# A change to a kernel

A Trainium2 kernel in raw Bass. Each change is traced through the code before it is run; then its result is given, and at the end why.

## The inputs

From the reference program:

~~~python
D_MODEL = 1024
BATCH = 1
SEQ = 1024
DEPTH = 1
N_META = 16
D_MIX = D_MODEL
LRU_WIDTH = D_MIX // 2
LRU_HEADS = 8
LRU_HEAD_DIM = LRU_WIDTH // LRU_HEADS
LRU_CONV = 4
LRU_C = 8.0
MLA_HEADS = 8
QK_NOPE = 64
QK_ROPE = 32
QK_DIM = QK_NOPE + QK_ROPE
V_DIM = (D_MIX - LRU_WIDTH) // MLA_HEADS
Q_LORA = 256
KV_LORA = 128
ROPE_THETA = 10000.0
Q_BLOCK = 128
D_FF = 2816
FFN_CONV = 3
EPS = 1e-6
NEG_INF = -1e30
IN_COLS = 2 * LRU_WIDTH + Q_LORA + KV_LORA + QK_ROPE
kernel_name = "hymba_rglru_mla_convglu_encoder"
_drawn_inputs = setup_inputs
def setup_inputs(seed: int = 0) -> dict:
    key = jax.random.key(seed)
    ks = jax.random.split(key, 32)
    f32 = jnp.float32
    def nrm(k, shape, fan_in):
        return jax.random.normal(k, shape, f32) * (fan_in ** -0.5)
    def gain(k, shape):
        return 1.0 + 0.02 * jax.random.normal(k, shape, f32)
    L = DEPTH
    a0 = jax.random.uniform(ks[10], (L, 2, LRU_WIDTH), f32, 0.9, 0.999)
    return {
        "x": jax.random.normal(ks[0], (BATCH, SEQ, D_MODEL), f32),
        "meta_tokens": jax.random.normal(ks[1], (N_META, D_MODEL), f32),
        "norm_mix_g": gain(ks[2], (L, D_MODEL)),
        "w_in": nrm(ks[3], (L, D_MODEL, IN_COLS), D_MODEL),
        "conv_lru_w": nrm(ks[4], (L, LRU_CONV, LRU_WIDTH), LRU_CONV),
        "conv_lru_b": 0.01 * jax.random.normal(ks[5], (L, LRU_WIDTH), f32),
        "lru_w_a": nrm(ks[6], (L, 2, LRU_HEADS, LRU_HEAD_DIM, LRU_HEAD_DIM), LRU_HEAD_DIM),
        "lru_b_a": 0.1 * jax.random.normal(ks[7], (L, 2, LRU_WIDTH), f32),
        "lru_w_x": nrm(ks[8], (L, 2, LRU_HEADS, LRU_HEAD_DIM, LRU_HEAD_DIM), LRU_HEAD_DIM),
        "lru_b_x": 0.1 * jax.random.normal(ks[9], (L, 2, LRU_WIDTH), f32),
        "lru_lambda": jnp.log(a0) - jnp.log1p(-a0),
        "lru_gate_g": gain(ks[11], (L, LRU_WIDTH)),
        "q_latent_g": gain(ks[12], (L, Q_LORA)),
        "w_uq": nrm(ks[13], (L, Q_LORA, MLA_HEADS * QK_DIM), Q_LORA),
        "kv_latent_g": gain(ks[14], (L, KV_LORA)),
        "w_ukv": nrm(ks[15], (L, KV_LORA, MLA_HEADS * (QK_NOPE + V_DIM)), KV_LORA),
        "q_norm_g": gain(ks[16], (L, QK_DIM)),
        "k_norm_g": gain(ks[17], (L, QK_DIM)),
        "mla_out_g": gain(ks[18], (L, MLA_HEADS * V_DIM)),
        "w_out": nrm(ks[19], (L, D_MIX, D_MODEL), D_MIX),
        "norm_ffn_g": gain(ks[20], (L, D_MODEL)),
        "w_ffn_up": nrm(ks[21], (L, D_MODEL, 2 * D_FF), D_MODEL),
        "conv_ffn_w": nrm(ks[22], (L, FFN_CONV, D_FF), FFN_CONV),
        "conv_ffn_b": 0.01 * jax.random.normal(ks[23], (L, D_FF), f32),
        "w_ffn_down": nrm(ks[24], (L, D_FF, D_MODEL), D_FF),
    }
def setup_inputs(seed=0):
    import zlib
    import numpy as np
    out = dict(_drawn_inputs(seed))
    spreads = {}
    factors = {'lru_b_a': 4.846,
     'lru_b_x': 3.138,
     'lru_gate_g': 5.191,
     'q_latent_g': 5.53,
     'kv_latent_g': 3.043,
     'q_norm_g': 5.045,
     'k_norm_g': 5.48,
     'mla_out_g': 5.512,
     'norm_ffn_g': 5.176,
     'conv_ffn_b': 8.0}
    for name, (base, spread) in spreads.items():
        noise = np.random.default_rng([zlib.crc32(name.encode()), seed]).standard_normal(out[name].shape)
        drawn = base * np.exp(spread * noise) if base else spread * noise
        out[name] = __import__('jax').numpy.asarray(drawn.astype(out[name].dtype))
    for name, factor in factors.items():
        out[name] = (out[name] * factor).astype(out[name].dtype)
    return out
~~~

## The kernel

This version passes the check below. Parts that the changes do not touch are left out, as marked.

~~~python
from contextlib import ExitStack
import numpy as np
import concourse.bass as bass
from concourse import mybir
F32 = mybir.dt.float32
F32R = mybir.dt.float32r
ACT = mybir.ActivationFunctionType
ALU = mybir.AluOpType
AX = mybir.AxisListType
P = 128
D = 1024
KD = D // P
META = 16
SEQ = 1024
T = META + SEQ
XT = SEQ // P
NT = XT + 1
# ... lines 18 to 21 left out
HEADS = 8
NOPE, ROPE = 64, 32
QK = NOPE + ROPE
VD = 64
QL, KVL = 256, 128
FF = 2816
NFF = FF // P
EPS = 1e-6
CH = [(0, 348), (348, 346), (694, 346)]
WORD = 4
def token_rows(i):
    return (P, META + P * i) if i < XT else (META, 0)
# ... lines 34 to 40 stand in the diff
class Place:
    BASE = 16512
    def __init__(self, nc):
        self.nc = nc
    def __call__(self, name, at, shape, dtype=F32, parts=P):
        words = int(np.prod(shape))
# ... lines 47 to 53 left out
def f32(ap):
    return ap.bitcast(F32)
def chain(eng, sem):
    n = [0]
    def link(ins):
        n[0] += 1
        ins.then_inc(sem, 1)
        eng.wait_ge(sem, n[0])
    return link
def split_products(nc, out, w_h, w_l, x_h, x_l, first, last):
    nc.tensor.matmul(out, w_h, x_h, start=first, stop=False)
    nc.tensor.matmul(out, w_h, x_l, start=False, stop=False)
    return nc.tensor.matmul(out, w_l, x_h, start=False, stop=last)
# ... lines 67 to 71 left out
    at = M_SMALL
# ... lines 73 to 81 left out
def mix_phase(nc, place, con, yl, cq, kpe_fm, psum, dram, sem):
    at = M_A
# ... lines 84 to 98 left out
    X = [place(f"lru_x{d}", at + T * (4 + d), (T,)) for d in range(2)]
    S = [place(f"lru_s{d}", at + T * (6 + d), (T,)) for d in range(2)]
# ... lines 101 to 105 left out
    par = con["par"]
# ... lines 107 to 114 left out
    for kind, f in order:
# ... lines 116 to 123 left out
    def bank(u):
        return psum[at_unit[u] % 8]
# ... lines 126 to 136 left out
        kind, f = tiles[n]
        eng.wait_ge(sem["unit_done"], at_unit[(kind, f, 2)] + 1)
    with nc.Block() as block:
        @block.sync
        def _(sp):
            sp.dma_start(par, dram["par"]).then_inc(sem["par_in"], 16)
# ... lines 143 to 162 left out
            for n, name in enumerate(["ident", "gqk", "rope_c", "rope_s"]):
                sp.dma_start(con[name], dram[name]).then_inc(sem["con_in"], 16)
# ... lines 165 to 167 left out
        def _(pool):
            link = chain(pool, sem["pool_link"])
            nc.gpsimd.memset(con["ones"], 1.0).then_inc(sem["ones"], 1)
            nc.gpsimd.memset(xpad[:, 0:2], 0.0).then_inc(sem["pads"], 1)
            nc.gpsimd.memset(xpad[:, T + 2:T + 3], 0.0).then_inc(sem["pads"], 1)
            def split_w(n):
# ... lines 174 to 179 left out
                nc.gpsimd.tensor_tensor(w_l[n % 2][:, :, 0:cols], raw, f32(w_h[n % 2][:, :, 0:cols]),
                                        ALU.subtract).then_inc(sem["w_split"], 1)
# ... lines 182 to 219 left out
        def _(act):
# ... lines 221 to 230 left out
            nc.scalar.activation(con["lam_t"][:, 1, :], con["lam_t"][:, 0, :], ACT.Exp, scale=-1.0).then_inc(sem["lam_e"], 1)
# ... lines 232 to 261 left out
        def _(dve):
            link = chain(dve, sem["dve_link"])
            dve.wait_ge(sem["par_in"], 16)
            for k in range(KD):
# ... lines 266 to 272 left out
                else:
                    dve.wait_ge(sem["x_acc"], k)
                    nc.vector.tensor_tensor(acc, acc, sq[k % 2], ALU.add).then_inc(sem["x_acc"], 1)
            link(nc.vector.tensor_scalar(con["hb"], par[:, COLS["gate_b"]:COLS["gate_b"] + 4 * LF], 0.5, None, ALU.mult))
            lt = con["lam_t"]
# ... lines 278 to 293 left out
            nc.vector.tensor_scalar(con["sp4n"], s, -LRU_C / 2, None, ALU.mult).then_inc(sem["lam_done"], 1)
            def variance(c):
                c0, cn = CH[c]
                wait_unit(dve, ("s", 0, c))
                nc.vector.tensor_scalar(rb[:, c0:c0 + cn], bank(("s", 0, c))[:, 0:cn], 1.0 / D, EPS,
                                        ALU.mult, ALU.add).then_inc(sem["unit_read_dve"], 1)
# ... lines 300 to 328 left out
            def recurrence(f):
# ... lines 330 to 335 left out
                for d in range(2):
# ... lines 337 to 339 left out
                    if d == 0:
                        nc.vector.tensor_tensor_scan(S[0], A[0], X[0], 0.0, ALU.mult, ALU.add).then_inc(sem["scanned"], 1)
                    else:
                        nc.vector.tensor_tensor_scan(S[1][:, ::-1], A[1][:, ::-1], X[1][:, ::-1], 0.0,
                                                     ALU.mult, ALU.add).then_inc(sem["scanned"], 1)
# ... lines 345 to 374 left out
        def _(pe):
# ... lines 376 to 392 left out
            for kind, f in order:
# ... lines 394 to 404 left out
                elif kind == "G":
                    pe.wait_ge(sem["gw_split"], 1)
                    pe.wait_ge(sem["xc_lo"], f + 1)
                    for u in units:
                        if u[:2] != ("G", f):
                            continue
                        _, _, d, w, c = u
                        c0, cn = CH[c]
                        m = 4 * f + 2 * d + w
                        wait_bank(pe, u)
                        split_products(nc, bank(u)[:, 0:cn], gw_h[:, m, :], gw_l[:, m, :], xc_h[:, c0:c0 + cn],
                                       xc_l[:, c0:c0 + cn], True, True).then_inc(sem["unit_done"], 1)
                else:
# ... lines 418 to 423 stand in the diff
def qkv_phase(nc, place, con, cq, kpe_fm, qk, v, bank, dram, sem):
    at = M_2
    c_h = place("c_h", at, (3, T), F32R); at += 3 * T
    c_l = place("c_l", at, (3, T), F32R); at += 3 * T
    NQ, NKV = HEADS * QK, HEADS * (NOPE + VD)
    uq_h = place("uq_h", at, (2, NQ), F32R); at += 2 * NQ
# ... lines 430 to 457 stand in the diff
            sp.dma_start(uq_raw, dram["w_uq"].rearrange("(k p) n -> p k n", p=P)).then_inc(sem["uq_in"], 16)
# ... lines 459 to 611 stand in the diff
                    cols = slice(b * NKV // 2, (b + 1) * NKV // 2)
                    ins = split_products(nc, kv_ps(i)[0:n, cols], c_h[:, 2, tok(i)], c_l[:, 2, tok(i)],
                                         ukv_h[:, cols], ukv_l[:, cols], True, True)
                ins.then_inc(sem["kv_mm"], 1)
M_YM = 53208 - (KD // 2) * (SEQ + 2) - 8
M_YM -= M_YM % 8
SLOTS = NT
def attention_phase(nc, place, con, qk, v, ym, bank, dram, sem):
    at = M_2
    q_h = [place(f"q_h{b}", at + T * b, (T,), F32R, QK + 1) for b in range(2)]; at += 2 * T
    q_l = [place(f"q_l{b}", at + T * b, (T,), F32R, QK) for b in range(2)]; at += 2 * T
    k_h = [place(f"k_h{b}", at + T * b, (T,), F32R, QK + 1) for b in range(2)]; at += 2 * T
    k_l = [place(f"k_l{b}", at + T * b, (T,), F32R, QK) for b in range(2)]; at += 2 * T
# ... lines 625 to 643 left out
    ident, ones = con["ident"], con["ones"]
# ... lines 645 to 669 left out
    def side_of(j):
        n = number[j]
        return bank([6, 7, 0, 1, 2, 3][n % 6] if n < first else 6 + (n - first) % 2, 1)
    def before(j):
        n = number[j]
        if n < first:
            return jobs[n - 6:n - 5] if n >= 6 else []
        return jobs[n - 2:n - 1] if n > first else jobs[n - 2:n]
    def hi_upto(j):
        return sum(HIGH.get(i[0], 0) for i in jobs[:number[j]])
# ... lines 680 to 685 stand in the diff
        return ym[half_of(h), h // 2, 0:SEQ]
    def rows(g):
        return P if g % SLOTS < XT else META
    G = HEADS * SLOTS
    def summed(g):
        return XT * (g // SLOTS) + max(g % SLOTS, 1)
    with nc.Block() as block:
        @block.sync
        def _(sp):
            sp.dma_start(sel, dram["sel"]).then_inc(sem["sel_in"], 16)
            for h in range(HEADS):
# ... lines 697 to 701 left out
            sp.wait_ge(sem["x_in"], 16 * HEADS)
# ... lines 703 to 705 left out
        def _(pool):
# ... lines 707 to 716 left out
            for h in range(HEADS + 1):
                for s in range(SLOTS):
                    g = SLOTS * h + s
                    n = rows(g)
                    if g < G:
                        pool.wait_ge(sem["e_full"], g + 1)
                        e = e_f[g % 3]
                        if s == 1:
                            if h >= 2:
                                pool.wait_ge(sem["side_done"], number[("l", h - 2)] + 1)
                            if h >= 1:
                                pool.wait_ge(sem["e_summed"], summed(g - 2))
                            nc.gpsimd.tensor_tensor(es[h % 2], e_f[(g - 1) % 3], e, ALU.add).then_inc(sem["e_summed"], 1)
                        elif s > 1:
                            if h >= 1 and s == 3:
                                pool.wait_ge(sem["o_sum"], h)
                            pool.wait_ge(sem["e_summed"], summed(g - 1))
                            nc.gpsimd.tensor_tensor(es[h % 2][0:n], es[h % 2][0:n], e[0:n], ALU.add)\
                              .then_inc(sem["e_summed"], 1)
                    if h >= 1 and s == 2:
                        pool.wait_ge(sem["o_hi"], h)
                        pool.wait_ge(sem["o_low"], h)
                        pool.wait_ge(sem["e_summed"], summed(min(g, G - 1)))
                        y = y_of(h - 1)
                        nc.gpsimd.tensor_tensor(y, y, o_lo[half_of(h - 1)], ALU.add).then_inc(sem["o_sum"], 1)
        @block.scalar
        def _(act):
            def job(j):
                kind, h = j
                b = h % 2
                side = side_of(j)
                if kind in HIGH or kind in BY_ACT:
                    act.wait_ge(sem["side_done"], number[j] + 1)
# ... lines 750 to 759 stand in the diff
                    ins = nc.scalar.activation(x_e.rearrange("p t h c -> p (t h) c")[:, :, 0:2],
                                               side[:, 0:NT * NX].rearrange("p (n c) -> p n c", c=2), ACT.Copy)
                elif kind == "xo":
                    ins = nc.scalar.activation(x_v[0:VD, 0, :], side[VD:P, 0:2 * NX], ACT.Copy)
                elif kind == "r":
                    if h:
                        act.wait_ge(sem["row_in"], 16 * h)
                    nc.scalar.activation(r_row, side[0:XT, 0:P], ACT.Copy, scale=-1.0).then_inc(sem["side_read_act"], 1)
# ... lines 768 to 778 left out
                ins.then_inc(sem["side_hi"], 1)
            act.wait_ge(sem["b_set"], 4)
            for h, s in steps:
                g = SLOTS * h + s
                if h >= 1 and s == 2:
# ... lines 784 to 786 left out
                    nc.scalar.activation(o_lo[half_of(h - 1)], o_ps[VD:P], ACT.Copy).then_inc(sem["o_low"], 1)
# ... lines 788 to 791 left out
                if 0 <= g < G:
                    n = rows(g)
                    act.wait_ge(sem["s_done"], g + 1)
                    if g >= 3:
                        act.wait_ge(sem["e_summed"], summed(g - 3))
                        act.wait_ge(sem["e_lo"], 2 * (g - 2))
                        act.wait_ge(sem["pv_done"], g - 2)
                    nc.scalar.activation(e_f[g % 3][0:n], s_ps(g)[0:n], ACT.Exp, scale=SCALE).then_inc(sem["e_full"], 1)
                    nc.scalar.activation(e_h[g % 3][0:n], s_ps(g)[0:n], ACT.Exp, scale=SCALE).then_inc(sem["e_hi"], 1)
# ... lines 801 to 808 left out
        def _(dve):
            link = chain(dve, sem["dve_link3"])
            n_hi = [0]
            def job(j):
# ... lines 813 to 815 left out
                if kind in HIGH:
                    n_hi[0] += HIGH[kind]
                    dve.wait_ge(sem["side_hi"], n_hi[0])
                elif kind not in BY_ACT:
                    dve.wait_ge(sem["side_done"], number[j] + 1)
# ... lines 821 to 832 stand in the diff
                elif kind == "am":
                    s3 = side[:, 0:XT * META].rearrange("p (i n) -> p i n", n=META)
                    link(nc.vector.tensor_reduce(mx3[:, 2 * XT:3 * XT], s3, AX.X, ALU.max))
                    wait_read(dve, ("a15", h))
                    ins = nc.vector.tensor_reduce(mx_all, mx3.rearrange("p (c t) -> p t c", c=3), AX.X, ALU.max)
                elif kind == "l":
                    ins = nc.vector.reciprocal(rl, side[:, 0:2 * XT].rearrange("p (i t) -> p i t", t=2)[:, :, 0])
                elif kind == "rt":
                    ins = nc.vector.tensor_tensor(rl_r[32:32 + XT], side[0:XT, 0:P], f32(rl_r[0:XT]), ALU.subtract)
# ... lines 842 to 850 left out
                elif kind == "xo":
                    link(nc.vector.tensor_tensor(x_v[0:VD, 1, :], side[0:VD, 0:2 * NX], x_v[0:VD, 0, :], ALU.add))
                    x4 = x_v[0:VD, 1, :].rearrange("p (h w c) -> p h w c", w=2, c=2)
# ... lines 854 to 862 left out
            for h, s in steps:
                g = SLOTS * h + s
                if h >= 1 and s == 2:
                    dve.wait_ge(sem["pv_done"], SLOTS * h)
                    nc.vector.tensor_copy(y_of(h - 1), o_ps[0:VD]).then_inc(sem["o_hi"], 1)
# ... lines 868 to 870 left out
                def low_half(c):
                    cs = slice(512 * c, 512 * c + 512)
                    nc.vector.tensor_tensor(e_l[(g - 1) % 2][0:n, cs], e_f[(g - 1) % 3][0:n, cs],
                                            f32(e_h[(g - 1) % 3][0:n, cs]), ALU.subtract).then_inc(sem["e_lo"], 1)
# ... lines 875 to 899 left out
        def _(pe):
            def tile_of(i):
                return slice(P * i, P * i + P) if i < XT else slice(SEQ, T)
            def job(j):
# ... lines 904 to 917 left out
                elif kind == "am":
                    pe.wait_ge(sem["side_hi"], hi_upto(j))
# ... lines 920 to 922 left out
                elif kind[0] == "a":
                    pe.wait_ge(sem["side_hi"], hi_upto(j))
# ... lines 925 to 961 left out
            def meta_pv(m):
                side = side_of(("xo", HEADS - 1))
                if m == 0:
                    wait_read(pe, ("xt", HEADS - 1))
# ... lines 966 to 975 left out
            def scores(g, c):
# ... lines 977 to 979 left out
                cs = slice(512 * c, 512 * c + 512)
# ... lines 981 to 991 left out
            def pv(g, c):
# ... lines 993 to 999 left out
                cs = slice(512 * c, 512 * c + 512)
# ... lines 1001 to 1021 left out
def out_phase(nc, place, con, yl, ym, h, hn_h, hn_l, bank, dram, sem):
    half = D // 2
    at = M_3
# ... lines 1025 to 1038 left out
    par, ident, ones = con["par"], con["ident"], con["ones"]
    stat = con["stat"].rearrange("p a b -> p (a b)")
    r_y, ss2, r2 = stat[:, 0:2 * NT], stat[:, 32:32 + NT], stat[:, 48:48 + NT]
    side = bank(6, 2)
# ... lines 1043 to 1053 left out
    with nc.Block() as block:
        @block.sync
        def _(sp):
# ... lines 1057 to 1069 left out
        def _(pool):
# ... lines 1071 to 1079 left out
        def _(act):
# ... lines 1081 to 1141 left out
        def _(dve):
# ... lines 1143 to 1170 left out
            def add_groups(u):
                c, i = units[u]
                n = rows(i)
                cs = slice(half * c, half * c + half)
# ... lines 1175 to 1210 left out
        def _(pe):
# ... lines 1212 to 1245 left out
def ffn_phase(nc, place, con, h, hn_h, hn_l, bank, dram, out, sem):
    at = M_3
# ... lines 1248 to 1258 left out
    at = M_YL
# ... lines 1260 to 1262 left out
    par = con["par"]
# ... lines 1264 to 1274 left out
    with nc.Block() as block:
        @block.sync
        def _(sp):
# ... lines 1278 to 1298 left out
        def _(pool):
            def low_up(t, e, first=False):
                pool.wait_ge(sem["up_hi"], t + 1)
                nc.gpsimd.tensor_tensor(up_l[e], up_raw, f32(up_h[e]), ALU.subtract).then_inc(sem["up_lo"], 1)
            def low_dn(t, e):
                pool.wait_ge(sem["dn_hi"], t + 1)
                nc.gpsimd.tensor_tensor(dn_l[e], dn_raw[e], f32(dn_h[e]), ALU.subtract).then_inc(sem["dn_lo"], 1)
# ... lines 1306 to 1314 left out
        def _(act):
            def high_up(t, e):
                act.wait_ge(sem["up_in"], 16 * t + 16)
                nc.scalar.activation(up_h[e], up_raw, ACT.Copy).then_inc(sem["up_hi"], 1)
            high_up(0, 0)
            high_up(1, 1)
            def group(g, down=True, more=True):
                for e in range(2):
# ... lines 1323 to 1333 left out
                    nc.scalar.activation(a_h[e], pr, ACT.Copy).then_inc(sem["a_hi"], 1)
                    act.wait_ge(sem["dn_in"][e], 16 * g + 16)
                    nc.scalar.activation(dn_h[e], dn_raw[e], ACT.Copy).then_inc(sem["dn_hi"], 1)
# ... lines 1337 to 1341 left out
        def _(dve):
# ... lines 1343 to 1346 left out
            def group(g, down=True):
                for e in range(2):
# ... lines 1349 to 1352 left out
                    nc.vector.tensor_scalar(cv, gs[:, 1:1 + SEQ], col("ffn_w", 3 * t), col("ffn_b", t),
                                            ALU.mult, ALU.add).then_inc(sem["conv_a"], 1)
                    dve.wait_ge(sem["conv_a"], 2 * t + 1)
                    nc.vector.scalar_tensor_tensor(out=cv, in0=gs[:, 2:2 + SEQ], scalar=col("ffn_w", 3 * t + 1), in1=cv,
                                                   op0=ALU.mult, op1=ALU.add).then_inc(sem["conv_a"], 1)
                    dve.wait_ge(sem["conv_a"], 2 * t + 2)
                    nc.vector.scalar_tensor_tensor(out=cv, in0=gs[:, 3:3 + SEQ], scalar=col("ffn_w", 3 * t + 2), in1=cv,
                                                   op0=ALU.mult, op1=ALU.add).then_inc(sem["conv2"], 1)
# ... lines 1361 to 1368 left out
                    nc.vector.tensor_tensor(a_l[e], pr, f32(a_h[e]), ALU.subtract).then_inc(sem["a_lo"], 1)
            def add_down(g):
                for u in range(NU):
# ... lines 1372 to 1376 left out
                    nc.vector.tensor_tensor(r, bank(5 + u % 3), r, ALU.add).then_inc(sem["dn_read"], 1)
# ... lines 1378 to 1380 left out
        def _(pe):
            def up(g, e, first):
# ... lines 1383 to 1386 left out
                for k in range(KD):
                    for c in range(3):
                        cs = slice(third * c, third * c + third)
# ... lines 1390 to 1394 left out
                for k in range(KD):
                    for c in range(2):
                        cs = slice(2 + 512 * c, 2 + 512 * c + 512)
# ... lines 1398 to 1400 left out
            def down(g):
# ... lines 1402 to 1404 left out
                for u in range(NU):
                    i, c = divmod(u, 2)
                    ts, cs = slice(P * i, P * i + P), slice(512 * c, 512 * c + 512)
                    if u >= 3:
                        pe.wait_ge(sem["dn_read"], NU * g + u - 2)
                    for e in range(2):
                        ins = split_products(nc, bank(5 + u % 3), a_h[e][:, ts], a_l[e][:, ts], dn_h[e][:, cs],
                                             dn_l[e][:, cs], e == 0, e == 1)
# ... lines 1413 to 1416 left out
                up(g, 1, False)
            def first(g):
                up(g, 0, True)
                up(g, 1, False)
            over_groups(pe, first, group, group)
            down(GROUPS - 1)
# ... lines 1423 to 1429 stand in the diff
up_in up_hi up_lo dn_hi dn_lo gate_mm up_mm gate_read conv_a conv2 silu prod a_hi a_lo dn_mm dn_read stored
dve_link5""".split()
def build(nc, dram, out):
    with ExitStack() as ctx:
        place = Place(nc)
        con = constants(place)
        sem = {n: ctx.enter_context(nc.semaphore(n)) for n in SEMS}
# ... lines 1437 to 1440 left out
        all_banks = ctx.enter_context(nc.psum_tensor("banks", [P, 8 * 512], F32))
        def bank(b, n=1):
            return all_banks[:, 512 * b:512 * (b + n)]
        yl = place("y_lru", M_YL, (LF, T))
        cq = place("cq", M_CQ, (3, T))
        kpe = place("kpe_fm", M_KPE, (T,), parts=ROPE)
        xpad = place("xpad", M_KPE, (T + 3,))
        mix_phase(nc, place, con, yl, cq, (kpe, xpad), [bank(b) for b in range(8)], dram, sem)
        qk = place("qk", M_QK, (NT, 2 * HEADS * QK))
        v = place("v", M_V, (NT, HEADS * 2 * VD), F32R)
        qkv_phase(nc, place, con, cq, kpe, qk, v, bank, dram, sem)
        ym = place("y_mla", M_YM, (KD // 2, SEQ + 2))
        attention_phase(nc, place, con, qk, v, ym, bank, dram, sem)
# ... lines 1454 to 1456 left out
        out_phase(nc, place, con, yl, ym, h, hn_h, hn_l, bank, dram, sem)
        ffn_phase(nc, place, con, h, hn_h, hn_l, bank, dram, out, sem)
def _pack(inputs):
    a = {k: np.ascontiguousarray(np.asarray(v)) for k, v in inputs.items()}
    h0 = np.concatenate([a["meta_tokens"], a["x"][0]], axis=0)
    def cols(v):
        v = v.reshape(-1, v.shape[-1] // P, P)
# ... lines 1464 to 1472 stand in the diff
        par[:, COLS[name]:COLS[name] + c.shape[1]] = c
    gw = np.zeros((P, LF, 2, 2, P), np.float32)
    for d in range(2):
        for w, name in enumerate(["lru_w_a", "lru_w_x"]):
            for h in range(8):
                o = 64 * (h % 2)
                gw[o:o + 64, h // 2, d, w, o:o + 64] = a[name][0, d, h]
    inv = (10000.0 ** (-np.arange(0, ROPE, 2, dtype=np.float32) / ROPE)).astype(np.float32)
    ang = np.arange(T, dtype=np.float32)[:, None] * inv[None, :]
    cos, sin = np.cos(ang), np.sin(ang)
# ... lines 1483 to 1487 left out
    gqk = np.broadcast_to(np.stack([a["q_norm_g"][0], a["k_norm_g"][0]])[None], (P, 2, QK))
# ... lines 1489 to 1517 left out
~~~

## The check

Each version is built for the chip and then run in the instruction-level simulator with its race detector on. The run must end, and the outputs must be finite and agree with the reference within bounds. A version can fail by a data race, a semaphore race, a deadlock, NaN or inf, wrong values, a read of memory that it has not written, or a refusal by the build. The simulator fills memory that was never written with NaN and refuses most reads of bytes that still belong to an earlier tile.

## Change 1, to the kernel above

~~~diff
--- before.py
+++ after.py
@@ -34,7 +34,7 @@
 COLS = {}
 _at = 0
 for _name, _n in [("mix_g", KD), ("conv_w", LF * TAPS), ("conv_b", LF), ("gate_b", LF * 4), ("lam", LF * 2),
-                  ("q_g", QL // P), ("kv_g", KVL // P), ("out_g", KD), ("ffn_w", NFF * 3), ("ffn_b", NFF)]:
+                  ("q_g", QL // P), ("kv_g", KVL // P), ("qk_g", 2), ("out_g", KD), ("ffn_w", NFF * 3), ("ffn_b", NFF)]:
     COLS[_name] = _at
     _at += _n
 NCOL = _at
@@ -418,6 +418,7 @@
                     project([(kind, f)], tiles.index((kind, f)))
 M_KPE = 53208 - (T + 8)
 M_CQ = M_KPE - 3 * T
+M_UQ = M_CQ - 2 * HEADS * QK - HEADS * (NOPE + VD)
 M_QK = M_A
 M_V = M_QK + NT * 2 * HEADS * QK
 M_2 = M_V + NT * HEADS * 2 * VD
@@ -430,28 +431,35 @@
     uq_l = place("uq_l", at, (2, NQ), F32R); at += 2 * NQ
     ukv_h = place("ukv_h", at, (NKV,), F32R); at += NKV
     ukv_l = place("ukv_l", at, (NKV,), F32R); at += NKV
-    csq = place("csq", at, (3, T)); at += 3 * T
-    uq_raw = place("uq_raw", at, (2, NQ))
-    kv1 = place("kvs1", at, (HEADS, NOPE + VD)); at += 2 * NQ
-    ukv_raw = place("ukv_raw", at, (NKV,)); at += NKV
-    sqs = place("squares", at, (1344,)); at += 1344
-    kvs = [place("kvs0", at, (HEADS, NOPE + VD)), kv1]; at += NKV
-    ra = place("rope_a", at, (2 * HEADS, ROPE)); at += 512
-    rp = place("rope_b", at, (2 * HEADS, ROPE)); at += 512
+    csq = place("csq", at, (3, T))
+    kvs = [place(f"kvs{b}", at + NKV * b, (HEADS, NOPE + VD)) for b in range(2)]
+    ra = place("rope_a", at + 2 * NKV, (2 * HEADS, ROPE))
+    rp = place("rope_b", at + 2 * NKV + 512, (2 * HEADS, ROPE)); at += 3 * T
+    sqs = place("squares", at, (1280,)); at += 1280
+    psq = place("kpe_sq", at, (NT, ROPE)); at += NT * ROPE
+    cg = place("rope_cg", at, (NT, 2, ROPE)); at += NT * 2 * ROPE
+    sg = place("rope_sg", at, (NT, 2, ROPE)); at += NT * 2 * ROPE
+    q_sb = [place(f"q_sb{b}", at + NQ * b, (NQ,)) for b in range(2)]; at += 2 * NQ
     assert at <= M_CQ, (at, M_CQ)
+    uq_raw = place("uq_raw", M_UQ, (2, NQ))
+    ukv_raw = place("ukv_raw", M_UQ + 2 * NQ, (NKV,))
+    assert M_UQ >= at - 2 * NQ
     qsq = sqs[:, 0:NQ].rearrange("p (h d) -> p h d", h=HEADS)
     ksq = sqs[:, NQ:NQ + HEADS * NOPE].rearrange("p (h d) -> p h d", h=HEADS)
-    psq = sqs[:, 1280:1280 + ROPE]
     par, ident, ones, stat = con["par"], con["ident"], con["ones"], con["stat"]
+    lt = con["lam_t"].rearrange("p a b -> p (a b)")
+    v_q, r_kv, v_pe = lt[:, 0:NT], lt[:, 16:16 + NT], lt[:, 32:32 + NT]
     half = ROPE // 2
-    q_ps = bank(0, 2).rearrange("p (b n) -> p b n", b=2)[:, :, 0:NQ // 2]
+    ST = 48
+    st_ps = bank(4, 1)[:, 0:NT * ST].rearrange("p (i n) -> p i n", n=ST)
+    def q_ps(i, b):
+        return bank([0, 1, 5][(2 * i + b) % 3])[:, 0:NQ // 2]
     def kv_ps(i):
         return bank(2 if i % 2 == 0 else 6, 2)
-    def st_ps(i):
-        return bank(4 + i % 2, 1)
     def tok(i):
         n, t0 = token_rows(i)
         return slice(t0, t0 + n)
+    PARTS = [(P, slice(0, XT)), (META, slice(XT, NT))]
     with nc.Block() as block:
         @block.sync
         def _(sp):
@@ -459,153 +467,185 @@
             sp.dma_start(ukv_raw, dram["w_ukv"]).then_inc(sem["ukv_in"], 16)
         @block.gpsimd
         def _(pool):
-            for k in range(3):
-                nc.gpsimd.tensor_tensor(csq[:, k, :], cq[:, k, :], cq[:, k, :], ALU.mult).then_inc(sem["csq"], 1)
+            nc.gpsimd.tensor_tensor(csq[:, 2, :], cq[:, 2, :], cq[:, 2, :], ALU.mult).then_inc(sem["csq"], 1)
             pool.wait_ge(sem["uq_hi"], 1)
             nc.gpsimd.tensor_tensor(uq_l, uq_raw, f32(uq_h), ALU.subtract).then_inc(sem["uq_lo"], 1)
-            pool.wait_ge(sem["ukv_hi"], 1)
-            nc.gpsimd.tensor_tensor(ukv_l, ukv_raw, f32(ukv_h), ALU.subtract).then_inc(sem["uq_lo"], 1)
+            g = con["gqk"][:, :, NOPE:QK].unsqueeze(1).broadcast_to((P, NT, 2, ROPE))
+            cs = con["rope_c"].unsqueeze(2).broadcast_to((P, NT, 2, ROPE))
+            sn = con["rope_s"].unsqueeze(2).broadcast_to((P, NT, 2, ROPE))
+            pool.wait_ge(sem["con_in"], 64)
+            nc.gpsimd.tensor_tensor(cg, cs, g, ALU.mult).then_inc(sem["tables"], 1)
+            nc.gpsimd.tensor_tensor(sg[:, :, :, 0:half], sn[:, :, :, 0:half], g[:, :, :, half:], ALU.mult)\
+              .then_inc(sem["tables"], 1)
+            nc.gpsimd.tensor_tensor(sg[:, :, :, half:], sn[:, :, :, half:], g[:, :, :, 0:half], ALU.mult)\
+              .then_inc(sem["tables"], 1)
+            pool.wait_ge(sem["tables"], 3)
+            pool.wait_ge(sem["st_mm"], 1)
             for i in range(NT):
                 n, _ = token_rows(i)
                 pool.wait_ge(sem["v_hi"], i + 1)
                 vt = v[0:n, i, :].rearrange("p (h d) -> p h d", h=HEADS)
                 nc.gpsimd.tensor_tensor(vt[:, :, VD:], kvs[i % 2][0:n, :, NOPE:], f32(vt[:, :, 0:VD]), ALU.subtract)\
                   .then_inc(sem["v_lo"], 1)
-                pool.wait_ge(sem["gained"], i + 1)
+                pool.wait_ge(sem["q_scaled"], i + 1)
+                pool.wait_ge(sem["k_scaled"], i + 1)
                 if i:
-                    pool.wait_ge(sem["roped"], 4 * i)
-                x = qk[0:n, i, :].rearrange("p (h d) -> p h d", d=QK)[:, :, NOPE:QK]
-                cs = con["rope_c"][0:n, i, :].unsqueeze(1).broadcast_to((n, 2 * HEADS, ROPE))
-                sn = con["rope_s"][0:n, i, :].unsqueeze(1).broadcast_to((n, 2 * HEADS, ROPE))
-                nc.gpsimd.tensor_tensor(ra[0:n], x, cs, ALU.mult).then_inc(sem["roped"], 1)
-                nc.gpsimd.tensor_tensor(rp[0:n, :, 0:half], x[:, :, half:], sn[:, :, 0:half], ALU.mult)\
+                    pool.wait_ge(sem["rope_done"], i)
+                x = qk[0:n, i, :].rearrange("p (g h d) -> p g h d", g=2, d=QK)[:, :, :, NOPE:QK]
+                ra4 = ra[0:n].rearrange("p (g h) d -> p g h d", g=2)
+                rp4 = rp[0:n].rearrange("p (g h) d -> p g h d", g=2)
+                ci = cg[0:n, i].unsqueeze(2).broadcast_to((n, 2, HEADS, ROPE))
+                si = sg[0:n, i].unsqueeze(2).broadcast_to((n, 2, HEADS, ROPE))
+                nc.gpsimd.tensor_tensor(ra4, x, ci, ALU.mult).then_inc(sem["roped"], 1)
+                nc.gpsimd.tensor_tensor(rp4[:, :, :, 0:half], x[:, :, :, half:], si[:, :, :, 0:half], ALU.mult)\
                   .then_inc(sem["roped"], 1)
-                nc.gpsimd.tensor_tensor(rp[0:n, :, half:], x[:, :, 0:half], sn[:, :, half:], ALU.mult)\
+                nc.gpsimd.tensor_tensor(rp4[:, :, :, half:], x[:, :, :, 0:half], si[:, :, :, half:], ALU.mult)\
                   .then_inc(sem["roped"], 1)
-                pool.wait_ge(sem["roped"], 4 * i + 3)
-                nc.gpsimd.tensor_tensor(x, ra[0:n], rp[0:n], ALU.add).then_inc(sem["roped"], 1)
         @block.scalar
         def _(act):
+            nc.scalar.activation(csq[:, 0, :], cq[:, 0, :], ACT.Square).then_inc(sem["csq_act"], 1)
             for k in range(3):
                 g = par[:, COLS["q_g"] + k:COLS["q_g"] + k + 1]
                 nc.scalar.activation(c_h[:, k, :], cq[:, k, :], ACT.Copy, scale=g).then_inc(sem["c_hi"], 1)
-            act.wait_ge(sem["uq_in"], 16)
-            nc.scalar.activation(uq_h, uq_raw, ACT.Copy).then_inc(sem["uq_hi"], 1)
-            act.wait_ge(sem["ukv_in"], 16)
-            nc.scalar.activation(ukv_h, ukv_raw, ACT.Copy).then_inc(sem["ukv_hi"], 1)
-            def kv_std(i):
+                if k == 1:
+                    act.wait_ge(sem["uq_in"], 16)
+                    nc.scalar.activation(uq_h, uq_raw, ACT.Copy).then_inc(sem["uq_hi"], 1)
+            act.wait_ge(sem["kv_var"], 2)
+            for n, ts in PARTS:
+                nc.scalar.activation(r_kv[0:n, ts], r_kv[0:n, ts], ACT.Sqrt).then_inc(sem["kv_std"], 1)
+            act.wait_ge(sem["st_mm"], 1)
+            for n, ts in PARTS:
+                nc.scalar.activation(psq[0:n, ts], st_ps[0:n, ts, 16:16 + ROPE], ACT.Square).then_inc(sem["pe_sq"], 1)
+            def head_std(i):
                 n, _ = token_rows(i)
-                act.wait_ge(sem["kv_var"], i + 1)
-                nc.scalar.activation(stat[0:n, i % 2, 1:2], stat[0:n, i % 2, 1:2], ACT.Sqrt).then_inc(sem["kv_std"], 1)
-            kv_std(0)
+                st = stat[0:n, i % 2]
+                act.wait_ge(sem["head_var"], 2 * i + 2)
+                nc.scalar.activation(st[:, 16:32], st[:, 16:32], ACT.Sqrt).then_inc(sem["head_std"], 1)
             for i in range(NT):
                 n, _ = token_rows(i)
-                st = stat[0:n, i % 2]
-                act.wait_ge(sem["q_mm"], i + 1)
+                if i >= 2:
+                    act.wait_ge(sem["q_scaled"], i - 1)
+                if i == 0:
+                    act.wait_ge(sem["uq_lo"], 1)
+                    act.wait_ge(sem["ukv_lo"], 1)
+                for b in range(2):
+                    act.wait_ge(sem["q_mm"], 2 * i + b + 1)
+                    nc.scalar.activation(q_sb[i % 2][0:n, b * NQ // 2:(b + 1) * NQ // 2], q_ps(i, b)[0:n], ACT.Copy)\
+                      .then_inc(sem["q_read"], 1)
                 if i:
-                    act.wait_ge(sem["summed"], 3 * i)
-                nc.scalar.activation(qsq[0:n].rearrange("p (b h) d -> p b (h d)", b=2), q_ps[0:n], ACT.Square)\
+                    act.wait_ge(sem["summed"], 2 * i)
+                    head_std(i - 1)
+                act.wait_ge(sem["q_read"], 2 * i + 2)
+                nc.scalar.activation(qsq[0:n].rearrange("p h d -> p (h d)"), q_sb[i % 2][0:n], ACT.Square)\
                   .then_inc(sem["squares"], 1)
                 act.wait_ge(sem["kv_mm"], i + 1)
-                act.wait_ge(sem["kv_rstd"], i + 1)
-                if i == 1:
-                    act.wait_ge(sem["uq_lo"], 2)
+                if i == 0:
+                    act.wait_ge(sem["kv_rstd"], 2)
                 if i >= 2:
                     act.wait_ge(sem["v_lo"], i - 1)
                     act.wait_ge(sem["k_scaled"], i - 1)
                 nc.scalar.activation(kvs[i % 2][0:n].rearrange("p h d -> p (h d)"), kv_ps(i)[0:n], ACT.Copy,
-                                     scale=st[:, 2:3]).then_inc(sem["kvs"], 1)
+                                     scale=r_kv[0:n, i:i + 1]).then_inc(sem["kvs"], 1)
                 act.wait_ge(sem["kvs"], i + 1)
                 nc.scalar.activation(ksq[0:n], kvs[i % 2][0:n, :, 0:NOPE], ACT.Square).then_inc(sem["squares"], 1)
-                nc.scalar.activation(psq[0:n], st_ps(i)[0:n, 32:32 + ROPE], ACT.Square).then_inc(sem["squares"], 1)
                 vt = v[0:n, i, :].rearrange("p (h d) -> p h d", h=HEADS)
                 nc.scalar.activation(vt[:, :, 0:VD], kvs[i % 2][0:n, :, NOPE:], ACT.Copy).then_inc(sem["v_hi"], 1)
-                if i + 1 < NT:
-                    kv_std(i + 1)
-                act.wait_ge(sem["head_var"], i + 1)
-                nc.scalar.activation(st[:, 16:32], st[:, 16:32], ACT.Sqrt).then_inc(sem["head_std"], 1)
+            head_std(NT - 1)
         @block.vector
         def _(dve):
             link = chain(dve, sem["dve_link2"])
+            nc.vector.tensor_tensor(csq[:, 1, :], cq[:, 1, :], cq[:, 1, :], ALU.mult).then_inc(sem["csq_dve"], 1)
+            dve.wait_ge(sem["ukv_in"], 16)
+            link(nc.vector.tensor_copy(ukv_h, ukv_raw))
+            nc.vector.tensor_tensor(ukv_l, ukv_raw, f32(ukv_h), ALU.subtract).then_inc(sem["ukv_lo"], 1)
             for k in range(3):
                 g = par[:, COLS["q_g"] + k:COLS["q_g"] + k + 1]
                 dve.wait_ge(sem["c_hi"], k + 1)
                 nc.vector.scalar_tensor_tensor(out=c_l[:, k, :], in0=cq[:, k, :], scalar=g, in1=f32(c_h[:, k, :]),
                                                op0=ALU.mult, op1=ALU.subtract).then_inc(sem["c_lo"], 1)
-            def latent_stats(i):
-                n, _ = token_rows(i)
-                dve.wait_ge(sem["st_mm"], i + 1)
-                link(nc.vector.tensor_scalar(stat[0:n, i % 2, 0:1], st_ps(i)[0:n, 0:1], EPS / QL, EPS * EPS,
-                                             ALU.mult, ALU.add))
-                nc.vector.tensor_scalar(stat[0:n, i % 2, 1:2], st_ps(i)[0:n, 2:3], 1.0 / KVL, EPS, ALU.mult, ALU.add)\
+            dve.wait_ge(sem["st_mm"], 1)
+            for n, ts in PARTS:
+                link(nc.vector.tensor_scalar(v_q[0:n, ts], st_ps[0:n, ts, 0], EPS / QL, EPS * EPS, ALU.mult, ALU.add))
+            for n, ts in PARTS:
+                nc.vector.tensor_scalar(r_kv[0:n, ts], st_ps[0:n, ts, 2], 1.0 / KVL, EPS, ALU.mult, ALU.add)\
                   .then_inc(sem["kv_var"], 1)
-            def kv_rstd(i):
-                n, _ = token_rows(i)
-                dve.wait_ge(sem["kv_std"], i + 1)
-                nc.vector.reciprocal(stat[0:n, i % 2, 2:3], stat[0:n, i % 2, 1:2]).then_inc(sem["kv_rstd"], 1)
-            latent_stats(0)
-            kv_rstd(0)
-            for i in range(NT):
+            dve.wait_ge(sem["kv_std"], 2)
+            for n, ts in PARTS:
+                nc.vector.reciprocal(r_kv[0:n, ts], r_kv[0:n, ts]).then_inc(sem["kv_rstd"], 1)
+            dve.wait_ge(sem["pe_sq"], 2)
+            for n, ts in PARTS:
+                link(nc.vector.tensor_reduce(v_pe[0:n, ts], psq[0:n, ts], AX.X, ALU.add))
+                link(nc.vector.tensor_scalar(v_pe[0:n, ts], v_pe[0:n, ts], QK * EPS, None, ALU.add))
+            def scale_q(i):
                 n, _ = token_rows(i)
                 st = stat[0:n, i % 2]
-                if i + 1 < NT:
-                    latent_stats(i + 1)
-                dve.wait_ge(sem["squares"], 3 * i + 1)
-                nc.vector.tensor_reduce(st[:, 16:24], qsq[0:n], AX.X, ALU.add).then_inc(sem["summed"], 1)
-                dve.wait_ge(sem["squares"], 3 * i + 3)
-                nc.vector.tensor_reduce(st[:, 24:32], ksq[0:n], AX.X, ALU.add).then_inc(sem["summed"], 1)
-                nc.vector.tensor_reduce(st[:, 3:4], psq[0:n], AX.X, ALU.add).then_inc(sem["summed"], 1)
-                if i + 1 < NT:
-                    kv_rstd(i + 1)
-                dve.wait_ge(sem["summed"], 3 * i + 3)
-                link(nc.vector.tensor_scalar(st[:, 4:5], st[:, 3:4], QK * EPS, None, ALU.add))
-                link(nc.vector.tensor_scalar(st[:, 16:24], st[:, 16:24], 1.0 / QK, st[:, 0:1], ALU.mult, ALU.add))
-                nc.vector.tensor_scalar(st[:, 24:32], st[:, 24:32], st[:, 4:5], 1.0 / QK, ALU.add, ALU.mult)\
-                  .then_inc(sem["head_var"], 1)
                 dve.wait_ge(sem["head_std"], i + 1)
                 link(nc.vector.reciprocal(st[:, 32:48], st[:, 16:32]))
-                x = qk[0:n, i, :].rearrange("p (h d) -> p h d", d=QK)
-                xq = x[:, 0:HEADS].rearrange("p (b h) d -> p b h d", b=2)
-                for b in range(2):
-                    rq = st[:, 32 + 4 * b:36 + 4 * b].unsqueeze(2).broadcast_to((n, 4, QK))
-                    ins = nc.vector.tensor_tensor(xq[:, b], q_ps[0:n, b].rearrange("p (h d) -> p h d", h=4), rq, ALU.mult)
-                    ins.then_inc(sem["q_scaled"], 1)
-                rk = st[:, 40:48].unsqueeze(2)
-                link(nc.vector.tensor_tensor(x[:, HEADS:, 0:NOPE], kvs[i % 2][0:n, :, 0:NOPE],
-                                             rk.broadcast_to((n, HEADS, NOPE)), ALU.mult))
-                kp = st_ps(i)[0:n, 32:32 + ROPE].unsqueeze(1).broadcast_to((n, HEADS, ROPE))
-                nc.vector.tensor_tensor(x[:, HEADS:, NOPE:QK], kp, rk.broadcast_to((n, HEADS, ROPE)), ALU.mult)\
+                x = qk[0:n, i, 0:NQ].rearrange("p (h d) -> p h d", d=QK)
+                nc.vector.tensor_tensor(x, q_sb[i % 2][0:n].rearrange("p (h d) -> p h d", d=QK),
+                                        st[:, 32:40].unsqueeze(2).broadcast_to((n, HEADS, QK)), ALU.mult)\
+                  .then_inc(sem["q_scaled"], 1)
+            def scale_k(i):
+                n, _ = token_rows(i)
+                x = qk[0:n, i, NQ:].rearrange("p (h d) -> p h d", d=QK)
+                rk = stat[0:n, i % 2, 40:48].unsqueeze(2)
+                nc.vector.tensor_tensor(x[:, :, 0:NOPE], kvs[i % 2][0:n, :, 0:NOPE], rk.broadcast_to((n, HEADS, NOPE)),
+                                        ALU.mult).then_inc(sem["k_nope"], 1)
+                kp = st_ps[0:n, i, 16:16 + ROPE].unsqueeze(1).broadcast_to((n, HEADS, ROPE))
+                nc.vector.tensor_tensor(x[:, :, NOPE:QK], kp, rk.broadcast_to((n, HEADS, ROPE)), ALU.mult)\
                   .then_inc(sem["k_scaled"], 1)
-                dve.wait_ge(sem["k_scaled"], i + 1)
-                dve.wait_ge(sem["q_scaled"], 2 * i + 2)
-                x4 = qk[0:n, i, :].rearrange("p (g h d) -> p g h d", g=2, h=HEADS)
-                gg = con["gqk"][0:n].unsqueeze(2).broadcast_to((n, 2, HEADS, QK))
-                nc.vector.tensor_tensor(x4, x4, gg, ALU.mult).then_inc(sem["gained"], 1)
+            def rope_sum(i):
+                n, _ = token_rows(i)
+                dve.wait_ge(sem["roped"], 3 * i + 3)
+                x = qk[0:n, i, :].rearrange("p (h d) -> p h d", d=QK)[:, :, NOPE:QK]
+                nc.vector.tensor_tensor(x, ra[0:n], rp[0:n], ALU.add).then_inc(sem["rope_done"], 1)
+            for i in range(NT + 2):
+                if i < NT:
+                    n, _ = token_rows(i)
+                    st = stat[0:n, i % 2]
+                    dve.wait_ge(sem["squares"], 2 * i + 1)
+                    nc.vector.tensor_reduce(st[:, 16:24], qsq[0:n], AX.X, ALU.add).then_inc(sem["summed"], 1)
+                if 1 <= i <= NT:
+                    scale_q(i - 1)
+                if i < NT:
+                    dve.wait_ge(sem["squares"], 2 * i + 2)
+                    nc.vector.tensor_reduce(st[:, 24:32], ksq[0:n], AX.X, ALU.add).then_inc(sem["summed"], 1)
+                    dve.wait_ge(sem["summed"], 2 * i + 2)
+                    nc.vector.tensor_scalar(st[:, 16:24], st[:, 16:24], 1.0 / QK, v_q[0:n, i:i + 1], ALU.mult, ALU.add)\
+                      .then_inc(sem["head_var"], 1)
+                    nc.vector.tensor_scalar(st[:, 24:32], st[:, 24:32], v_pe[0:n, i:i + 1], 1.0 / QK, ALU.add, ALU.mult)\
+                      .then_inc(sem["head_var"], 1)
+                if 1 <= i <= NT:
+                    scale_k(i - 1)
+                if i >= 2:
+                    rope_sum(i - 2)
         @block.tensor
         def _(pe):
+            pe.wait_ge(sem["csq_act"], 1)
+            pe.wait_ge(sem["csq_dve"], 1)
+            pe.wait_ge(sem["csq"], 1)
             pe.wait_ge(sem["con_in"], 64)
             for i in range(NT):
                 n, _ = token_rows(i)
-                if i == 0:
-                    pe.wait_ge(sem["csq"], 3)
-                if i >= 2:
-                    pe.wait_ge(sem["k_scaled"], i - 1)
-                st = st_ps(i)[0:n]
+                st = st_ps[0:n, i]
                 for k in range(2):
                     nc.tensor.matmul(st[:, 0:2], csq[:, k, tok(i)], ones[:, 0:2], start=k == 0, stop=k == 1)
                 nc.tensor.matmul(st[:, 2:4], csq[:, 2, tok(i)], ones[:, 0:2], start=True, stop=True)
-                nc.tensor.transpose(st[:, 32:32 + ROPE], kpe_fm[:, tok(i)], ident[0:ROPE, 0:ROPE]).then_inc(sem["st_mm"], 1)
-                if i == 0:
-                    pe.wait_ge(sem["c_lo"], 3)
-                    pe.wait_ge(sem["uq_lo"], 2)
-                if i:
-                    pe.wait_ge(sem["q_scaled"], 2 * i)
+                ins = nc.tensor.transpose(st[:, 16:16 + ROPE], kpe_fm[:, tok(i)], ident[0:ROPE, 0:ROPE])
+            ins.then_inc(sem["st_mm"], 1)
+            pe.wait_ge(sem["c_lo"], 3)
+            pe.wait_ge(sem["uq_lo"], 1)
+            pe.wait_ge(sem["ukv_lo"], 1)
+            for i in range(NT):
+                n, _ = token_rows(i)
                 for b in range(2):
+                    if 2 * i + b >= 3:
+                        pe.wait_ge(sem["q_read"], 2 * i + b - 2)
                     cols = slice(b * NQ // 2, (b + 1) * NQ // 2)
                     for k in range(2):
-                        ins = split_products(nc, q_ps[0:n, b], c_h[:, k, tok(i)], c_l[:, k, tok(i)],
+                        ins = split_products(nc, q_ps(i, b)[0:n], c_h[:, k, tok(i)], c_l[:, k, tok(i)],
                                              uq_h[:, k, cols], uq_l[:, k, cols], k == 0, k == 1)
-                ins.then_inc(sem["q_mm"], 1)
+                    ins.then_inc(sem["q_mm"], 1)
                 if i >= 2:
                     pe.wait_ge(sem["kvs"], i - 1)
                 for b in range(2):
@@ -680,6 +720,9 @@
     def wait_read(eng, j):
         same = [i for i in jobs[:number[j] + 1] if (i[0] in BY_ACT) == (j[0] in BY_ACT)]
         eng.wait_ge(sem["side_read_act" if j[0] in BY_ACT else "side_read_dve"], len(same))
+    gain = {w: con["par"][0:QK, COLS["qk_g"] + i:COLS["qk_g"] + i + 1] for i, w in enumerate("qk")}
+    def low(out, x, g, high):
+        return nc.vector.scalar_tensor_tensor(out=out, in0=x, scalar=g, in1=f32(high), op0=ALU.mult, op1=ALU.subtract)
     def half_of(h):
         return slice(VD * (h % 2), VD * (h % 2) + VD)
     def y_of(h):
@@ -750,10 +793,12 @@
                 if kind[:2] in ("tq", "tk"):
                     c = int(kind[2])
                     out = (q_h if kind[1] == "q" else k_h)[b]
-                    ins = nc.scalar.activation(out[0:QK, 512 * c:512 * c + 512], side[0:QK], ACT.Copy)
+                    ins = nc.scalar.activation(out[0:QK, 512 * c:512 * c + 512], side[0:QK], ACT.Copy,
+                                               scale=gain[kind[1]])
                 elif kind == "tm":
-                    nc.scalar.activation(q_h[b][0:QK, SEQ:T], side[0:QK, 0:META], ACT.Copy).then_inc(sem["side_hi"], 1)
-                    ins = nc.scalar.activation(k_h[b][0:QK, SEQ:T], side[0:QK, META:2 * META], ACT.Copy)
+                    nc.scalar.activation(q_h[b][0:QK, SEQ:T], side[0:QK, 0:META], ACT.Copy, scale=gain["q"])\
+                      .then_inc(sem["side_hi"], 1)
+                    ins = nc.scalar.activation(k_h[b][0:QK, SEQ:T], side[0:QK, META:2 * META], ACT.Copy, scale=gain["k"])
                 elif kind == "rt":
                     ins = nc.scalar.activation(rl_r[0:XT], side[0:XT, 0:P], ACT.Copy)
                 elif kind == "xt":
@@ -821,12 +866,10 @@
                 if kind[:2] in ("tq", "tk"):
                     cs = slice(512 * int(kind[2]), 512 * int(kind[2]) + 512)
                     hi, lo = (q_h[b], q_l[b]) if kind[1] == "q" else (k_h[b], k_l[b])
-                    ins = nc.vector.tensor_tensor(lo[:, cs], side[0:QK], f32(hi[0:QK, cs]), ALU.subtract)
+                    ins = low(lo[:, cs], side[0:QK], gain[kind[1]], hi[0:QK, cs])
                 elif kind == "tm":
-                    nc.vector.tensor_tensor(q_l[b][:, SEQ:T], side[0:QK, 0:META], f32(q_h[b][0:QK, SEQ:T]), ALU.subtract)\
-                      .then_inc(sem["q_low_meta"], 1)
-                    ins = nc.vector.tensor_tensor(k_l[b][:, SEQ:T], side[0:QK, META:2 * META], f32(k_h[b][0:QK, SEQ:T]),
-                                                  ALU.subtract)
+                    low(q_l[b][:, SEQ:T], side[0:QK, 0:META], gain["q"], q_h[b][0:QK, SEQ:T]).then_inc(sem["q_low_meta"], 1)
+                    ins = low(k_l[b][:, SEQ:T], side[0:QK, META:2 * META], gain["k"], k_h[b][0:QK, SEQ:T])
                 elif kind[0] == "a" and kind != "am":
                     i = int(kind[1:])
                     ins = nc.vector.tensor_reduce(mx3[:, i:i + 1], side, AX.X, ALU.max)
@@ -1423,7 +1466,7 @@
 SEMS = """par_in gw_in con_in x_hi x_sq x_lo x_acc ones pads w_split gw_split xc_hi xc_lo a_ready a_sq scanned gelu y_lru
 lam_e lam_done var std conv gate_in unit_done unit_read_act unit_read_dve var_lru sqrt_lru pool_link act_link dve_link
 uq_in ukv_in csq uq_hi ukv_hi uq_lo v_hi v_lo gained roped c_hi c_lo kv_var kv_std kv_rstd q_mm kv_mm st_mm squares
-summed kvs k_scaled q_scaled head_var head_std dve_link2
+summed kvs k_scaled q_scaled head_var head_std dve_link2 tables csq_act csq_dve pe_sq ukv_lo q_read k_nope rope_done
 sel_in b_set e_summed e_full e_hi e_lo es_lo es_hi side_done side_hi side_read_act side_read_dve s_done pv_done o_low
 o_sum y_mla xo_mm xo_low x_lo2 x_y x_exp q_low_meta dve_link3 o_hi x_max x_row_in x_in row_in x_prob
 wo_lo wo_hi res_in y_hi y_lo ysq ysum y_var y_std yss_mm wo_mm h_done h_sq h_var h_std hn hn_t hn_hi hn_lo dve_link4
@@ -1464,9 +1507,12 @@
         return v.transpose(1, 0, 2).reshape(-1, P).T
     par = np.zeros((P, NCOL), np.float32)
     gate_b = np.stack([a["lru_b_a"][0], a["lru_b_x"][0]], 1).reshape(4, LRU)
+    head_g = np.zeros((2, P), np.float32)
+    head_g[:, 0:NOPE] = np.stack([a["q_norm_g"][0], a["k_norm_g"][0]])[:, 0:NOPE]
+    head_g[:, NOPE:QK] = 1.0
     for name, v in [("mix_g", a["norm_mix_g"][0]), ("conv_w", a["conv_lru_w"][0]), ("conv_b", a["conv_lru_b"][0]),
                     ("gate_b", gate_b), ("lam", a["lru_lambda"][0]), ("q_g", a["q_latent_g"][0]),
-                    ("kv_g", a["kv_latent_g"][0]),
+                    ("kv_g", a["kv_latent_g"][0]), ("qk_g", head_g.reshape(-1)),
                     ("out_g", np.concatenate([a["lru_gate_g"][0], a["mla_out_g"][0]])),
                     ("ffn_w", a["conv_ffn_w"][0]), ("ffn_b", a["conv_ffn_b"][0])]:
         c = cols(v)
~~~

### Trace

1. Hunks in order.
- `COLS` gains `qk_g` (2) after `kv_g`.
- `M_UQ` is new.
- The qkv layout is redone: `kvs`, `ra` and `rp` sit over `csq`; `psq` gets a place of its own; `cg`, `sg` and `q_sb` are new; the raw weights move to `M_UQ`; `v_q`, `r_kv` and `v_pe` live in `lam_t`. `st_ps` becomes bank 4 for all tiles, and `q_ps` rotates over banks 0, 1 and 5.
- Pool: one square, rope tables, rope products from them.
- Act: square 0, early statistics, `q_sb` copies, delayed `head_std`.
- DVE: square 1, `ukv` split, statistics, and a pipeline of `scale_q`, `scale_k` and `rope_sum`.
- PE: all statistics first, then products with `q_read`.
- Attention: `gain` and `low` in the `tq`, `tk` and `tm` jobs.
- `SEMS` gains eight names; `_pack` fills `qk_g`.

2. Is the parameter column right? `q_g` takes two columns and `kv_g` the next, so `COLS["q_g"] + k` with k=2 still reaches `kv_g`. `head_g.reshape(-1)` has 256 values, and `cols` gives (128, 2): column 0 for q, column 1 for k. Rows 0..63 hold the gain, rows 64..95 hold 1.0. All later names go through `COLS`. The list grows from 151 to 153 columns; the allocation of `par` is left out.

3. Space. T=1040 gives `M_KPE`=52160, `M_CQ`=49040 and `M_UQ`=49040-2560=46480. From `M_2`: c 6240, split weights 5120, csq 3120, squares 1280, psq 288, cg 576, sg 576, q_sb 1536. The sum is 18736 words, against 20432 before. The old assertion held, so `M_A` <= 49040-23040-20432=5568. The new one is then satisfied. `M_UQ >= at - 2*NQ` needs `M_A`+40240 <= 46480, so `M_A` <= 6240: satisfied. `ukv_raw` ends at 46480+1536+1024=49040, exactly `M_CQ`.

4. Aliases. Can `q_sb` land on live `uq_raw`? Possibly on its bytes, but at i=0 Act waits `uq_lo` 1 and `ukv_lo` 1 first; `uq_lo` follows Pool's read, which waited for Act's `uq_hi`. `kvs` (2048 words), `ra` (512) and `rp` (512) fill 3072 of the 3120 words of `csq`. Act's first `kvs` follows `kv_mm` 1 and an earlier `st_mm` 1; Pool waits `st_mm` 1 before `ra`. The increment sits on the last transpose, and the Trainium skill's page "TensorE: Matmul & The Clock Gate" states that matmuls complete in program order. All reads of `csq` are thus over. PE waited for `csq_act`, `csq_dve` and `csq`, so the three writes precede too.

5. `lam_t` as a home for statistics: the slices need 41 flattened columns. Its shape is on a left-out line; the printed lines show three dims and nothing more. `r_kv` is in place: DVE `kv_var` 2, Act sqrt to `kv_std` 2, DVE reciprocal to `kv_rstd` 2, Act waits that at i=0. `PARTS` handles 128 rows by 8 tiles and 16 rows by the last, so no unwritten PSUM row is read.

6. PSUM bank 4. Do Act and DVE read it together? DVE reads for `v_q` (linked) and `r_kv`, then waits `kv_std` and `pe_sq` 2. Act reads it for `psq` only after `kv_var` 2. DVE reads again in `scale_k(0)`, after `pe_sq`. The two engines never meet there. For accumulation, k=0 and k=1 of columns 0:2 are adjacent; the following `start=True` in columns 2:4 clears bits, not data, as the skill's page "PSUM — Partial Sum Buffer" states, and the finished group adds nothing later. Tile 8 ends at column 432 of 512.

7. Query banks. Unit 0 in bank 0, 1 in bank 1, 2 in bank 5, 3 in bank 0. Unit 3 waits `q_read` 1, unit 4 waits 2, unit 17 waits 15. Each names the previous user of its bank, and Act is now the only reader. The kv pairs are 2,3 and 6,7; i=2 waits `kvs` 1.

8. Loop order. At i=0 Act makes `squares` 1 and 2; DVE makes `summed` 1, 2 and `head_var` 2. Act i=1 reads q, waits `summed` 2, runs `head_std(0)` after `head_var` 2, then overwrites `qsq`. DVE i=1 waits `squares` 3, runs `scale_q(0)` on `head_std` 1, waits `squares` 4, then `scale_k(0)`. Act i=2 waits `q_scaled` 1, `v_lo` 1 and `k_scaled` 1; DVE i=1 has all it needs from Act i=1. Middle, Act i=4: `q_scaled` 3 comes from DVE i=3, which needs `squares` 7 and `head_std` 3, both from Act i=3; `v_lo` 3 needs Pool past i=1, which needs `q_scaled` 2, `k_scaled` 2 and `rope_done` 1, all from DVE i=2. Last: `head_std(8)` waits `head_var` 18 from DVE i=8; DVE i=9 scales tile 8, and i=10 runs `rope_sum(8)` on `roped` 27. No cycle appears.

9. Does the unlinked `k_nope` leave a race? Its read of `kvs[i % 2]` must end before Act's write two tiles later, and Act waits only for `k_scaled` i-1, carried by the next DVE instruction. The PSUM page calls the VectorE queue strict FIFO, and increments fire on completion. The later instruction's completion therefore covers the earlier one's read. This is a WAR, not the same-engine stale read that the VectorE page warns about: `scale_k` reads reciprocals already passed through `link`. `stat[.., 32:48]` is rewritten by `scale_q(i+2)` after `head_std`, and Act had waited for `k_scaled` i+1 before it.

10. Rope. `cg` = cos·g. The first half of `sg` = sin[0:16]·g[16:32], multiplied by x[16:32]; the second half mirrors it. That equals rotation after the gain, and `qk_g` is 1.0 on those rows, so no gain is applied twice. Patterns have at most three free dims: (9,2,16) and (2,8,32). `tables` 3 precedes their use. `ra` and `rp` are rewritten only after `rope_done` i. `rope_sum` waits `roped` 3i+3, after Pool has read all of x's rope part.

11. Splits. DVE now makes `ukv_h` (linked) and `ukv_l`; PE waits `ukv_lo`. `uq_lo` reaches exactly 1, and every remaining wait asks 1. `c_lo` 3 covers `c_h` through `c_hi`.

12. Attention gain. After the transpose the partition is the head dim, so `par[0:QK]` is one gain per partition. Act writes the high half as scale·side; `low` computes side·g - high, with one PSUM input and an SBUF second input. Both tile halves and both meta parts are covered. Row QK of `q_h` is untouched. The transposes themselves are left out. `q_low_meta` and `side_hi` counts are unchanged.

13. Every new semaphore used is in `SEMS`. The squares' sums are still taken before the gain, so the norms are unchanged.

14. Weighing: no fault stands. The riskiest new access is Act's overwrite of `kvs` while the `k_nope` read is guarded only by `act.wait_ge(sem["k_scaled"], i - 1)`; FIFO completion closes it. The unseen width of `lam_t` and constants space remain as residual doubt. The forecast is a pass.

Verdict before the run: it passes the check (chance of passing: 83 in 100).

### Result

The version passed the check.

## Why change 1 passed

A near version failed with a data race:

~~~text
PsumBankConflict: PSUM bank conflict (core 0): Activation READ(banks) and the earlier DVE READ(banks) both use PSUM bank 4, partitions 0-31, and nothing orders them: the earlier instruction is DVE instruction #144 and engine Activation is only synchronized with DVE instructions through #143.
[cut]
~~~

From that version to this one:

~~~diff
--- before.py
+++ after.py
@@ -566,8 +566,8 @@
             dve.wait_ge(sem["st_mm"], 1)
             for n, ts in PARTS:
+                link(nc.vector.tensor_scalar(v_q[0:n, ts], st_ps[0:n, ts, 0], EPS / QL, EPS * EPS, ALU.mult, ALU.add))
+            for n, ts in PARTS:
                 nc.vector.tensor_scalar(r_kv[0:n, ts], st_ps[0:n, ts, 2], 1.0 / KVL, EPS, ALU.mult, ALU.add)\
                   .then_inc(sem["kv_var"], 1)
-            for n, ts in PARTS:
-                link(nc.vector.tensor_scalar(v_q[0:n, ts], st_ps[0:n, ts, 0], EPS / QL, EPS * EPS, ALU.mult, ALU.add))
             dve.wait_ge(sem["kv_std"], 2)
             for n, ts in PARTS:
~~~

The weakest place is bank 4. `st_ps = bank(4, 1)` now holds the statistics of all tiles, and both DVE and Activation read it. Activation does `act.wait_ge(sem["kv_var"], 2)` before its `psq` squares, so that wait orders it only behind DVE instructions up to the second `kv_var` increment.

In this version both `v_q` reads come first, each through `link`, and the `r_kv` reads that increment `kv_var` follow. Two increments therefore cover all four DVE reads. DVE reads the bank again in `scale_k`, after `dve.wait_ge(sem["pe_sq"], 2)`.

The near version put the `v_q` reads after the `kv_var` ones. `link` makes only DVE wait for them. The message says Activation is synchronized through #143 and the earlier DVE read is #144. Likely #143 is the second `r_kv` read, #144 the first `v_q` read and the Activation read the first `psq` square; the message names no lines.

The deciding rule, in the message and on the skill's PSUM page, is that two engines' accesses to one bank and quadrant must be ordered, reads against reads included. The page reports such collisions as errors on trn2; the near version on a chip is not run.

The trace in hindsight. The forecast was right. Step 6 decided it: it lists the `v_q` and `r_kv` reads, Activation's start after `kv_var` 2, and DVE's return after `pe_sq` 2. It does not spell out that `v_q` must precede the `kv_var` increments. Step 14 ranks the `kvs` overwrite as riskiest, while the near run points to bank 4.

The bases 52160, 49040 and 46480, the sums 18736 and 20432, the limits 5568 and 6240, column 432 and the last counts 18 and 27 all recount.

Steps 2, 5 and 14 left the widths of `par`, `lam_t` and the constants to unprinted lines; the pass settles those doubts for the build and the simulator.

To carry over. When a change lets two engines read one PSUM bank, list every read before the semaphore increment the other engine waits on, and check that no read of that bank comes after it unguarded; a chain wait on the reader's own engine orders nothing for the other.
